# A change to a kernel

A Trainium2 kernel in Tile for eight cores. Each change is traced through the code before it is run; then its result is given, and at the end why.

## The inputs

From the reference program:

~~~python
D_MODEL = 2048
BATCH = 1
SEQ = 512
DEPTH = 1
CHUNK = 64
MEM_LEN = 256
EPS = 1e-6
GDN_HEAD_DIM = 128
GDN_WIDTH = D_MODEL // 2
GDN_HEADS = GDN_WIDTH // GDN_HEAD_DIM
CONV_WIDTH = 4
S5_WIDTH = D_MODEL // 2
S5_GROUP = 16
S5_GROUPS = S5_WIDTH // S5_GROUP
S5_STATE = 64
XA_HEADS = 4
XA_WIDTH = D_MODEL // 2
XA_HEAD_DIM = XA_WIDTH // XA_HEADS
N_BRANCHES = 3
IN_SPLITS = (3 * GDN_WIDTH, GDN_WIDTH, GDN_HEADS, GDN_HEADS, S5_WIDTH, S5_WIDTH, XA_WIDTH, XA_WIDTH, N_BRANCHES * D_MODEL)
kernel_name = 'hybrid_gdn_s5_memxattn_block'
_drawn_inputs = setup_float32
def setup_float32(seed: int = 0) -> dict:
    key = jax.random.key(0)
    ks = jax.random.split(key, 28)
    f32 = jnp.float32
    L, G, P = DEPTH, S5_GROUPS, S5_STATE
    def nrm(k, shape, scale):
        return jax.random.normal(k, shape, f32) * scale
    in_width = sum(IN_SPLITS)
    dt = jnp.exp(jax.random.uniform(ks[6], (L, GDN_HEADS), f32, math.log(1e-3), math.log(1e-1)))
    n_idx = jnp.arange(P, dtype=f32)
    return {
        'x': nrm(ks[0], (BATCH, SEQ, D_MODEL), 1.0),
        'mem': nrm(ks[1], (BATCH, MEM_LEN, D_MODEL), 1.0),
        'norm_g': 1.0 + nrm(ks[2], (L, D_MODEL), 0.02),
        'w_in': nrm(ks[3], (L, D_MODEL, in_width), D_MODEL ** -0.5),
        'conv_w': nrm(ks[4], (L, CONV_WIDTH, 3 * GDN_WIDTH), CONV_WIDTH ** -0.5),
        'gdn_a_log': jnp.log(jax.random.uniform(ks[5], (L, GDN_HEADS), f32, 1.0, 16.0)),
        'gdn_dt_bias': dt + jnp.log(-jnp.expm1(-dt)),
        'gdn_norm_g': 1.0 + nrm(ks[7], (L, GDN_HEAD_DIM), 0.02),
        's5_lambda_re': -0.5 + nrm(ks[8], (L, G, P), 0.01),
        's5_lambda_im': math.pi * n_idx + nrm(ks[9], (L, G, P), 0.01),
        's5_log_dt': jax.random.uniform(ks[10], (L, G), f32, math.log(1e-3), math.log(1e-1)),
        's5_b_re': nrm(ks[11], (L, G, P, S5_GROUP), (2 * S5_GROUP) ** -0.5),
        's5_b_im': nrm(ks[12], (L, G, P, S5_GROUP), (2 * S5_GROUP) ** -0.5),
        's5_c_re': nrm(ks[13], (L, G, S5_GROUP, P), (2 * P) ** -0.5),
        's5_c_im': nrm(ks[14], (L, G, S5_GROUP, P), (2 * P) ** -0.5),
        's5_d': nrm(ks[15], (L, S5_WIDTH), 1.0),
        's5_w_glu': nrm(ks[16], (L, S5_WIDTH, 2 * S5_WIDTH), S5_WIDTH ** -0.5),
        'mem_norm_g': 1.0 + nrm(ks[17], (L, D_MODEL), 0.02),
        'w_kv_mem': nrm(ks[18], (L, D_MODEL, 2 * XA_WIDTH), D_MODEL ** -0.5),
        'w_br_a': nrm(ks[19], (L, GDN_WIDTH, D_MODEL), GDN_WIDTH ** -0.5),
        'w_br_b': nrm(ks[20], (L, S5_WIDTH, D_MODEL), S5_WIDTH ** -0.5),
        'w_br_c': nrm(ks[21], (L, XA_WIDTH, D_MODEL), XA_WIDTH ** -0.5),
        'w_out': nrm(ks[22], (L, D_MODEL, D_MODEL), D_MODEL ** -0.5),
        'final_g': 1.0 + nrm(ks[23], (D_MODEL,), 0.02),
    }
def setup_float32(seed=0):
    import zlib
    import numpy as np
    out = dict(_drawn_inputs(seed))
    spreads = {}
    factors = {'norm_g': 5.057,
     'gdn_norm_g': 31.615,
     's5_lambda_re': 64.0,
     's5_lambda_im': 64.0,
     's5_log_dt': 64.0,
     's5_b_re': 64.0,
     's5_b_im': 64.0,
     's5_c_re': 64.0,
     's5_c_im': 64.0,
     'mem_norm_g': 8.0,
     'final_g': 8.274}
    for name, (base, spread) in spreads.items():
        noise = np.random.default_rng([zlib.crc32(name.encode()), seed]).standard_normal(out[name].shape)
        drawn = base * np.exp(spread * noise) if base else spread * noise
        out[name] = __import__('jax').numpy.asarray(drawn.astype(out[name].dtype))
    for name, factor in factors.items():
        out[name] = (out[name] * factor).astype(out[name].dtype)
    return out
def setup_inputs():
    return {k: jnp.asarray(v).astype(jnp.bfloat16) for k, v in setup_float32(0).items()}
~~~

## The kernel

This version passes the check below. Parts that the changes do not touch are left out, as marked.

~~~python
import numpy as np
import ml_dtypes
from concourse import bass, mybir
BF = mybir.dt.bfloat16
F32 = mybir.dt.float32
ALU = mybir.AluOpType
ACT = mybir.ActivationFunctionType
AX = ("core_a", "core_b", "hbm")
EPS = 1e-6
MAGIC = 12582912.0
DBG = False
SLACK = 0.45
TWO_PI = 6.283185307179586
def input_shard_spec():
    return {
        "gdn_a_log": (None, AX),
        "gdn_dt_bias": (None, AX),
        "s5_lambda_re": (None, AX, None),
        "s5_lambda_im": (None, AX, None),
        "s5_log_dt": (None, AX),
        "s5_b_re": (None, AX, None, None),
        "s5_b_im": (None, AX, None, None),
# ... lines 23 to 46 left out
def kernel(tc, ins, outs):
    nc = tc.nc
    T = nc.tensor
    clk = [0.0]
# ... lines 51 to 53 left out
    class Eng:
        def __init__(self, eng, key, base, per):
            self.eng, self.key, self.base, self.per = eng, key, base, per
        def __getattr__(self, name):
# ... lines 58 to 60 left out
            def call(*a, **k):
                n = 1
                for d in (a[0] if a else k["out"]).shape[1:]:
                    n *= d
                t = max(now[0], busy[self.key]) + self.base + n * self.per
                fn_ = a[2] if name == "activation" and len(a) > 2 else None
                if fn_ is not None and fn_ != ACT.Copy:
                    need = {ACT.Sin: 9, ACT.Ln: 5}.get(fn_, 0)
# ... lines 69 to 75 left out
    V = Eng(nc.vector, "V", 0.12, 0.001)
    S = Eng(nc.scalar, "S", 0.1, 0.0008)
    G = Eng(nc.gpsimd, "G", 0.48, 0.0012)
# ... lines 79 to 83 left out
    def pj(shape, name="pj", dt=F32):
        return ps.tile(shape, dt, name=name, tag="pj", bufs=3)
    def pt(shape, tag):
        return ps.tile(shape, F32, name="pj", tag=tag, bufs=2)
    held = {"tp": 0, "gd": 0}
    def free(tag):
        held[tag] -= 1
    def tp(shape, dt=F32, name="tp"):
        held["tp"] += 1
        return ps.tile(shape, dt, name=name, tag="tp", bufs=2)
    def gd(shape, dt=F32, name="gd"):
        held["gd"] += 1
        return ps.tile(shape, dt, name=name, tag="gd", bufs=2)
    def s5(shape, dt=F32, name="s5"):
        return ps.tile(shape, dt, name=name, tag="s5", bufs=1)
    def mm(out, lhsT, rhs, start=True, stop=True):
        n = 1
        for d in rhs.shape[1:]:
            n *= d
        clk[0] += max(n, 48) * 0.000516
        now[0] = max(now[0], clk[0] + 0.1)
        return T.matmul(out, lhsT=lhsT, rhs=rhs, start=start, stop=stop)
    def tr(out, in_, idn):
        clk[0] += 0.067
        now[0] = max(now[0], clk[0] + 0.1)
        return T.transpose(out, in_, idn)
    def bc(ap, shape):
        return ap.to_broadcast(shape)
    x = ins["x"][0]
    w_in = ins["w_in"][0]
    def f2(shape, dt, name):
        return sb.tile(shape, dt, name=name, tag="f2", bufs=8)
    def b1(shape, dt=BF, name="b1"):
        return sb.tile(shape, dt, name=name, tag="b1", bufs=16)
    g8 = lambda n: sb.tile([128, 8, 512], BF, name=n, tag="g8", bufs=6)
    uTk = [sb.tile([128, 8, 256], BF, name=f"uT{q}") for q in range(4)]
    gba = sb.tile([64, 8, 32], BF, name="gba")
    gm, gKV, gA, gY, gC, gB = g8("gm"), g8("gKV"), g8("gA"), g8("gY"), g8("gC"), g8("gB")
    ev, chains, pend = {}, [], []
    dq = [17.6]
    def gather(dst, src, key, dur=2.913):
        s = cc.sems[next(sem_i)]
        inc = cc.remote_dma_broadcast_einops(dst, src, remote_sem=s, repeat="R p f -> S p R f")
        cc.wait_inc(s, inc, acquire=[dst])
        dq[0] = max(dq[0], now[0] + 0.4) + dur
        ev[key] = dq[0] + 0.3
        if DBG: print("GATHER", key, round(now[0], 1), round(dq[0], 1))
    def loaded(key, dur):
        dq[0] = max(dq[0], now[0] + 1.5) + dur
        ev[key] = dq[0] + 0.9
        if DBG: print("LOAD", key, round(now[0], 1), round(dq[0], 1))
    def fence(ap):
        V.memset(ap, 0.0)
# ... lines 137 to 141 left out
    cb = sb.tile([128, cb_np.shape[1]], BF, name="cb")
    cbd = nc.inline_tensor(cb_np, name="cbc")
    ngr = sb.tile([32, 128], BF, name="ngr")
    xs = sb.tile([96, 2048], BF, name="xs", tag="xt", bufs=4)
    prow = sb.tile([32, 128], BF, name="prow")
    ldt2 = sb.tile([4, 2], BF, name="ldt2")
    T1 = sb.tile([128, 2, 8, 4, 2, 16], BF, name="T1", tag="xt", bufs=4)
    xm = sb.tile([128, 4, 512], BF, name="xm", tag="xt", bufs=4)
    Bd = sb.tile([128, 2, 4, 2, 16], BF, name="Bd")
    Kb = f2([128, 8, 128], BF, "Kb")
    pcv = sb.tile([32, 128], BF, name="pcv")
    warm = b1([128, 512], BF, "warm")
    pre = sb.tile([128, 2], F32, name="pre")
# ... lines 155 to 158 left out
    wba = sb.tile([128, 16, 16], BF, name="wba")
# ... lines 160 to 167 left out
    cf = sb.tile([128, cf_np.shape[1]], F32, name="cf")
# ... lines 169 to 171 left out
    bri = sb.tile([128, 2, 4, 16], BF, name="bri")
    cri = sb.tile([128, 2, 64], BF, name="cri")
# ... lines 174 to 178 left out
    def wload(col0, n, tag, bufs, src=w_in, name="w", key=None, dur=2.913, slot=None):
        w = slot if slot is not None else sb.tile([128, 16, n], BF, name=name, tag=tag, bufs=bufs)
        if key:
            fence(w[:, 0, 0:1])
        nc.sync.dma_start(out=w[:], in_=src[:, bass.ds(col0, n)].rearrange("(k p) n -> p k n", p=128))
        if key:
            loaded(key, dur)
        return w
    w1k, w2k = ("w128", 5), ("w256", 4)
    wk_ = wload(pid * 128 + 1024, 128, *w1k, name="wk_")
    wt_ = {"wq": sb.tile([128, 16, 128], BF, name="wq_", tag="w128", bufs=5)}
    def wq_load(h):
        nc.sync.dma_start(out=wt_["wq"][:, 8 * h:8 * h + 8, :],
                          in_=w_in[1024 * h:1024 * h + 1024, bass.ds(pid * 128, 128)].rearrange("(k p) n -> p k n", p=128))
    wq_load(0)
    conv_w = ins["conv_w"][0]
    one8 = sb.tile([128, 8], F32, name="one8")
# ... lines 196 to 199 left out
    al = sb.tile([128, 2], BF, name="al")
# ... lines 201 to 206 left out
    ones_bf = sb.tile([128, 1], BF, name="ones_bf")
    V.memset(ones_bf[:], 1.0)
    c128 = sb.tile([128, 1], BF, name="c128")
    V.memset(c128[:], 128.0)
    mh = sb.tile([128, 8], F32, name="mh")
    V.memset(mh[:], -0.5)
    pw = pj([128, 512], "warmp")
    gT = sb.tile([128, 32], F32, name="gT")
    ss = sb.tile([96, 2], F32, name="ss")
    rs = sb.tile([96, 1], F32, name="rs")
    xn = [f2([96, 1024], BF, f"xn{h}") for h in range(2)]
    sba = sb.tile([64, 8, 4], BF, name="sba")
    sm_ = b1([128, 16, 32], BF, "smem")
    sxs = []
    def start():
# ... lines 222 to 235 left out
        S.activation(xn[1][:], xs[:, 1024:2048], ACT.Copy, scale=rs[:])
        put("xn1", 0.0)
        now[0] = busy["V"]
        yield 1
# ... lines 240 to 264 left out
        for k in range(16):
            mm(pba[:], sxs[k // 4][:, k % 4, :], wba[:, k, :], k == 0, k == 15)
        put("t0", 0.1)
        yield 0.3
        pbv = pba[:].rearrange("p (q e) -> p e q", q=2)
# ... lines 270 to 273 left out
        for h in range(2):
            V.tensor_tensor(sm_[:, 8 * h:8 * h + 8, :], pxt[h][:, :, 64:96], bc(gT[:, 16 + 8 * h:24 + 8 * h].unsqueeze(2), [128, 8, 32]), ALU.mult)
        put("ba_sent", 0.0)
    def wslot():
        return sb.tile([128, 16, 128], BF, name="w128", tag="w128", bufs=5)
    uv = [t[:].rearrange("p r (k n) -> p r k n", k=4) for t in uTk]
    mv = gm[:].rearrange("p r (k n) -> p r k n", k=16)
    def u_all(k):
        return uv[k // 4][:, :, k % 4, :]
    def u_tile(k, t):
        return uv[k // 4][:, 2 * t:2 * t + 2, k % 4, :]
    ba = sb.tile([128, 4, 2], F32, name="ba")
    sm = lambda n, c, dt=F32: sb.tile([128, c], dt, name=n)
    def put(key, lat):
        if DBG: print("PUT", key, round(clk[0],1), round(now[0],1), {k: round(v,1) for k,v in busy.items()}, held)
        ev[key] = (now[0] if lat < 3 else now[0] + lat)
    def ok(key):
        if key[0] == "#":
            return held[key[1:]] < 2
        if key == "dma":
            return dq[0] <= clk[0] + 4.0
        return ev.get(key, 1e9) <= clk[0]
    def spawn(gen, lat, pr=5):
        chains.append([max(clk[0], now[0]) if lat < 2 else now[0] + lat, gen, pr])
        chains.sort(key=lambda c: c[2])
    def after(lat, fn):
        pend.append((max(now[0], clk[0]) + 0.05, fn))
    def run_pending():
        for item in sorted([i for i in pend if i[0] <= clk[0]], key=lambda i: i[0]):
            pend.remove(item)
            now[0] = clk[0]
            item[1]()
    def ready(c):
        if isinstance(c, tuple):
            return c[0] <= clk[0] and busy[c[1]] <= clk[0] + SLACK
        return ok(c) if isinstance(c, str) else c <= clk[0]
    def when(c):
        if isinstance(c, tuple):
            return max(c[0], busy[c[1]] - SLACK)
        if c == "dma":
            return dq[0] - 4.0
        return ev.get(c, 1e9) if isinstance(c, str) else c
    def step_chain():
        for c in chains:
            if ready(c[0]):
                now[0] = clk[0]
                r = next(c[1], None)
                if r is None:
                    chains.remove(c)
                else:
                    c[0] = r if isinstance(r, str) else now[0]
                    if isinstance(r, str) and r[0] == "@":
                        c[0] = (clk[0] if last[0] == r[1] else now[0] - 0.1, r[1])
                return True
        return False
    def run(dense):
        cur = []
        while dense or cur or chains or pend:
# ... lines 332 to 352 left out
            for d in dense:
                ts.append(max([ev.get(n, 1e9) for n in d[0]] or [0.0]))
            nxt = min(ts)
            assert nxt < 1e8, ("stuck", [c[0] for c in chains], [d[0] for d in dense])
            clk[0] = max(clk[0], nxt)
    def proj(w, rhs, c0, n, done, nk=16, chunk=1):
        def gen():
            p = pj([128, n])
            for k in range(nk):
                r = rhs(k)
                o = p[:].rearrange("p (r n) -> p r n", r=r.shape[1]) if len(r.shape) == 3 else p[:]
                mm(o, w()[:, k, c0:c0 + 128], r, k == 0, k == nk - 1)
                if k % chunk == chunk - 1 and k < nk - 1:
                    yield 1
            after(0.15, lambda: done(p))
        return gen
    s5v, gv, feat = {}, {}, {}
    clk[0] = now[0] = 9.4
    held.update(tp=0, gd=0)
    busy.update(V=12.1, S=12.3, G=14.3)
    def s5_pre():
        yield "par"
        par = sb.tile([128, 32], F32, name="par")
# ... lines 376 to 391 left out
        mg = sb.tile([128, 4, 9], F32, name="mg")
# ... lines 393 to 401 left out
        def frac(dst, src, tmp):
            V.tensor_scalar(tmp, src, MAGIC, MAGIC, ALU.add, ALU.subtract)
            V.tensor_tensor(dst, src, tmp, ALU.subtract)
# ... lines 405 to 412 left out
        ph = sb.tile([128, 2, 4, 73], F32, name="ph", tag="f2", bufs=8)
        pt = sb.tile([128, 2, 4, 73], F32, name="pt", tag="f2", bufs=8)
# ... lines 415 to 425 left out
        sc = sb.tile([128, 2, 4, 73], F32, name="sc")
# ... lines 427 to 437 left out
        Cb = sb.tile([128, 2, 2, 64], BF, name="Cb")
# ... lines 439 to 446 left out
        Ct = sb.tile([128, 2, 128], F32, name="Ct")
# ... lines 448 to 452 left out
        Pr, Pi = (sb.tile([128, 4, 9], F32, name=n) for n in ("Pr", "Pi"))
# ... lines 454 to 477 left out
        Bb = sb.tile([128, 2, 4, 16], F32, name="Bb")
# ... lines 479 to 510 left out
        LU = sb.tile([128, 2, 8, 128], BF, name="LU", tag="xt", bufs=4)
# ... lines 512 to 521 left out
        s5v["LU"] = LU
        put("LU", 0.0)
        E = sb.tile([128, 2, 4, 9, 32], BF, name="E", tag="xt", bufs=4)
        sh2 = [128, 2, 9, 32]
# ... lines 526 to 552 left out
        m8 = sb.tile([128, 2, 4, 64], F32, name="m8")
# ... lines 554 to 557 left out
        s5v.update(LU=LU, E=E, Kb=Kb, m8=m8, sc=sc, dcol=dcol)
        put("s5pre", 1.5)
    spawn(start(), 0.0, -1)
    spawn(s5_pre(), 0.0, 3.5)
    pcT = sb.tile([128, 32], F32, name="pcT")
    gn05 = sb.tile([128, 1], F32, name="gn05")
    zs = b1([128, 512], BF, "zsa")
    rqk = sb.tile([128, 8], F32, name="rqk")
    rq, rk = rqk[:, 0:4], rqk[:, 4:8]
    def conv_w_t():
        yield "u0"
        yield "#tp"
        pp = tp([128, 32], BF)
        tr(pp[:], pcv[:], ident[0:32, 0:32])
        yield 0.3
        yield "@V"
        V.tensor_copy(pcT[:], pp[:])
        free("tp")
        yield "@V"
        V.tensor_scalar(gn05[:], pcT[:, 12:13], 0.5, None, ALU.mult)
        put("pcT", 0.0)
    spawn(conv_w_t(), 0.5, 0)
    def conv(b, p):
        yield "pcT"
        pad = sb.tile([128, 515], BF, name=f"pad{b}", tag="pad", bufs=2)
# ... lines 583 to 603 left out
        if b == 2:
            put("v", 0.7)
            return
        yield 0.6
# ... lines 608 to 613 left out
        for c in range(4):
            mm(pnorm[:, c:c + 1], sq[:, c * 128:(c + 1) * 128], c128[:, 0:1] if b == 0 else ones_bf[:, 0:1])
        yield 0.2
        h = slice(4 * b, 4 * b + 4)
        yield "@V"
        V.tensor_scalar(rqk[:, h], pnorm[:], (512 if b == 0 else 4) * EPS, None, ALU.add)
        free("gd")
        yield "@G"
        G.tensor_tensor(rqk[:, h], rqk[:, h], mh[:, 0:4], ALU.pow)
        put("knorm" if b else "qnorm", 1.0)
    def decay():
        yield "ba"
# ... lines 626 to 700 left out
        gv.update(eg=eg, edm=edm, beta=beta, bv25=bv25, egr=egr)
        put("decay", 0.7)
        put("egr", 0.7)
    def gdn():
        yield "knorm"
# ... lines 706 to 710 left out
        edms = sb.tile([128, 4, 128], BF, name="edms", tag="b1", bufs=16)
# ... lines 712 to 720 left out
        def tok(src, nm):
            p = tp([128, 4, 128], BF)
            for c in range(4):
                tr(p[:, c, :], src[:, c * 128:(c + 1) * 128], ident)
            return p
        def scal(a):
            return bc(a.unsqueeze(2), [128, 4, 128])
        t4 = lambda n, dt=BF: sb.tile([128, 4, 128], dt, name=n, tag="b1", bufs=16)
# ... lines 729 to 759 left out
        U = t4("U")
# ... lines 761 to 764 left out
        def y2(n):
            return sb.tile([128, 2, 128], BF, name=n, tag="h2", bufs=12)
        sh2h = [128, 2, 128]
        YX = [None, None]
        def inverse(h):
            Y = y2("Y")
# ... lines 771 to 777 left out
            X = y2("X")
# ... lines 779 to 783 left out
            for li in range(6):
                Y, X = YX[h]
# ... lines 786 to 790 left out
                P = y2("P")
# ... lines 792 to 813 left out
                yield 0.5
            put(f"inv{h}", 0.0)
        spawn(inverse(0), 0.6, 0.8)
        spawn(inverse(1), 1.2, 0.8)
# ... lines 818 to 830 left out
        QK = t4("QK")
# ... lines 832 to 842 left out
        def Yc(c):
            return YX[c // 2][0][:, c % 2, :]
# ... lines 845 to 886 left out
        for c in range(4):
# ... lines 888 to 897 left out
            vn = sb.tile([128, 128], BF, name="vn", tag="vn", bufs=2)
# ... lines 899 to 902 left out
            if c < 3:
# ... lines 904 to 907 left out
                Sn = sb.tile([128, 128], BF, name="Sn", tag="Sn", bufs=2)
                if c:
                    yield "@V"
                    V.scalar_tensor_tensor(Sn[:], St[:], eg[:, 8 + c:9 + c], pS[:], ALU.mult, ALU.add)
                else:
                    yield "@V"
                    V.tensor_copy(Sn[:], pS[:])
# ... lines 915 to 922 left out
            S.activation(sb.tile([128, 128], BF, name="oj", tag="oj", bufs=2)[:], pO[:, c % 2], ACT.Square, accum_out=os4[:, c:c + 1])
            if c % 2:
                spawn(finish(c, pO), 0.6, 0.7)
    def s5_main():
        yield "LU"
        yield "xm"
        LU = s5v["LU"]
# ... lines 930 to 938 left out
        Vt = sb.tile([128, 2, 4, 64], F32, name="Vt", tag="f2", bufs=8)
# ... lines 940 to 955 left out
        gs = sb.tile([128, 2, 4, 64], F32, name="gs", tag="f2", bufs=8)
# ... lines 957 to 959 left out
        hp = sb.tile([128, 2, 4, 64], BF, name="hp")
# ... lines 961 to 999 left out
        ys = sb.tile([128, 512], F32, name="ys", tag="f2", bufs=8)
        yield "@V"
        V.scalar_tensor_tensor(ys[:], xb[:], dcol, pY5[:].rearrange("p n j -> p (n j)"), ALU.mult, ALU.add)
        y2 = sb.tile([128, 512], F32, name="y2", tag="f2", bufs=8)
# ... lines 1004 to 1013 left out
        yg = sb.tile([128, 512], BF, name="yg", tag="b1", bufs=16)
# ... lines 1015 to 1022 left out
    w2 = lambda n: sb.tile([128, 16, 256], BF, name=n, tag="w256", bufs=4)
    s_kv, s_q, s_zc = w2("wkv"), w2("wqa"), w2("wzc")
    uTh = sb.tile([128, 4, 4, 4, 64], BF, name="uTh", tag="w256", bufs=4)
    def u_half(k):
        return uTh[:, k // 4, :, k % 4, :]
    def m_all(k):
        return mv[:, :, k, :]
    def wbr_load(nm):
        w = sb.tile([128, 8, 256], BF, name=nm, tag="w128", bufs=5)
        fence(w[:, 0, 0:1])
        nc.sync.dma_start(out=w[:], in_=ins[nm][0].rearrange("(k p) n -> p k n", p=128))
        wt_[nm] = w
        loaded(nm, 1.57)
    fgb = sb.tile([128, 256], BF, name="fgb")
    def loads():
# ... lines 1038 to 1066 left out
        yield "q done"
        yield "dma"
        wgl = sb.tile([128, 8, 2, 128], BF, name="wgl", tag="w128", bufs=5)
        fence(wgl[:, 0, 0, 0:1])
        for q in range(2):
            nc.sync.dma_start(out=wgl[:, :, q, :], in_=ins["s5_w_glu"][0][:, bass.ds(pid * 128 + q * 1024, 128)].rearrange("(k p) n -> p k n", p=128))
            loaded("wgl", 1.456)
        wt_["gl"] = wgl
        yield "KVd"
        yield "dma"
        wt_["g0"] = wload(pid * 256 + 8208, 256, *w2k, name="wgt0", key="gw0", dur=3.15)
        yield "z done"
        yield "dma"
        wbr_load("w_br_a")
        yield "Qd"
        yield "dma"
        wt_["g2"] = wload(pid * 256 + 8208 + 4096, 256, *w2k, name="wgt2", key="gw2", dur=3.15)
        yield "v done"
        yield "xm"
        yield "dma"
        wbr_load("w_br_b")
        yield "dma"
        wbr_load("w_br_c")
        yield "ZCd"
        yield "dma"
        wt_["g1"] = wload(pid * 256 + 8208 + 2048, 256, *w2k, name="wgt1", key="gw1", dur=3.15)
        yield "dma"
        wo = sb.tile([128, 16, 256], BF, name="wo", tag="w256", bufs=4)
        fence(wo[:, 0, 0:1])
        nc.sync.dma_start(out=wo[:], in_=ins["w_out"][0].rearrange("(k p) n -> p k n", p=128))
        loaded("wo", 3.178)
        wt_["o"] = wo
        yield "dma"
        xr = f2([128, 4, 256], BF, "xr")
        wt_["xr"] = xr
        fence(xr[:, 0, 0:1])
        nc.sync.dma_start(out=xr[:], in_=x[:, bass.ds(pid * 256, 256)].rearrange("(t p) n -> p t n", p=128))
        nc.sync.dma_start(out=fgb[:], in_=ins["final_g"][:].unsqueeze(0).to_broadcast([128, 256]))
        loaded("xr", 1.0)
    spawn(loads(), 0.0, 2)
    kvs, qT, vm = (b1([128, 2, 256], BF, n) for n in ("kvs", "qT", "vm"))
    kv = f2([128, 2, 2, 256], BF, "kv")
    kT, vT = kv[:, 0], kv[:, 1]
    zcp = b1([128, 2, 256], F32, "zcp") if False else sb.tile([128, 2, 256], F32, name="zcp", tag="f2", bufs=8)
    oc = b1([128, 2, 256], BF, "oc")
    def kv_send():
        gather(gKV[:], kvs[:].rearrange("p a b -> p (a b)"), "gKV")
        yield "gKV"
        nc.sync.dma_start(out=kv[:].rearrange("p s a b -> p s (a b)"), in_=gKV[:, bass.ds(pair, 2), :])
        loaded("kv", 0.73)
        spawn(v_trans(), 1.0)
    def v_trans():
        yield "kv"
        yield "#tp"
        pvm = tp([128, 2, 256], BF)
        for m in range(2):
            for d in range(2):
                tr(pvm[:, m, d * 128:(d + 1) * 128], vT[:, d, m * 128:(m + 1) * 128], ident)
        yield 0.3
        yield "@S"
        S.copy(vm[:], pvm[:])
        free("tp")
        put("vm", 0.6)
    def attend():
        yield "vm"
        yield "#tp"
        psc = tp([128, 2, 256])
        for t in range(2):
            for d in range(2):
                mm(psc[:, t, :], qT[:, d, t * 128:(t + 1) * 128], kT[:, d, :], d == 0, d == 1)
        yield 0.3
        mx, nmx, sme = sm("mx", 2), sm("nmx", 2), sm("sme", 2)
        yield "@V"
        V.tensor_reduce(mx[:], psc[:], mybir.AxisListType.X, ALU.max)
        yield "@V"
        V.tensor_scalar(nmx[:], mx[:], -1.0 / 16, None, ALU.mult)
        yield 0.9
        pe = f2([128, 2, 256], F32, "pe")
        for t in range(2):
            yield "@S"
            S.activation(pe[:, t, :], psc[:, t, :], ACT.Exp, bias=nmx[:, t:t + 1], scale=1.0 / 16, accum_out=sme[:, t:t + 1])
        free("tp")
        yield 1.0
        yield "@V"
        V.reciprocal(sme[:], sme[:])
        pm = b1([128, 2, 256], BF, "pm")
        yield "@V"
        V.tensor_tensor(pm[:], pe[:], bc(sme[:].unsqueeze(2), [128, 2, 256]), ALU.mult)
        yield 0.9
        yield "#tp"
        ppT = tp([128, 2, 256], BF)
        for m in range(2):
            for t in range(2):
                tr(ppT[:, m, t * 128:(t + 1) * 128], pm[:, t, m * 128:(m + 1) * 128], ident)
        yield 0.3
        pmT = b1([128, 2, 256], BF, "pmT")
        yield "@S"
        S.copy(pmT[:], ppT[:])
        free("tp")
        yield "ZCd"
        yield 0.7
        yield "#tp"
        po = tp([128, 2, 256])
        for d in range(2):
            for m in range(2):
                mm(po[:, d, :], vm[:, m, d * 128:(d + 1) * 128], pmT[:, m, :], m == 0, m == 1)
        yield 0.2
        yield "@V"
        V.scalar_tensor_tensor(oc[:], po[:], 0.5, zcp[:], ALU.mult, ALU.mult)
        free("tp")
        gather(gC[:], oc[:].rearrange("p a b -> p (a b)"), "gC")
    def start_conv(b, key):
        def done(p):
            spawn(conv(b, p), 0.0, 1 if b else 2)
            put(key, 0.0)
        return done
    def z_done(p):
        tz = b1([128, 512], BF, "tza")
        S.activation(tz[:], p[:], ACT.Tanh, scale=0.5)
        def fin():
            V.scalar_tensor_tensor(zs[:], tz[:], 1.0, p[:], ALU.add, ALU.mult)
        after(0.6, fin)
        put("z done", 0.0)
    def xb_done(p):
        xb = f2([128, 512], F32, "xb")
        xbb = b1([128, 512], BF, "xbb")
        S.copy(xbb[:], p[:])
        S.copy(xb[:], p[:])
        s5v.update(xb=xb, xbb=xbb)
        def fin():
            for g in range(4):
                V.tensor_copy(xm[g * 32:g * 32 + 32, g, :], xbb[g * 32:g * 32 + 32, :])
            put("xm", 1.0)
        after(0.7, fin)
    def copy_to(dst, key=None, then=None):
        def done(p):
            S.copy(dst, p[:])
            if key:
                put(key, 0.0)
            if then:
                spawn(then(), 0.5)
        return done
    def zc_done(d):
        def done(p):
            tz = sb.tile([128, 256], BF, name="tzc", tag="tzc", bufs=2)
            S.activation(tz[:], p[:], ACT.Tanh, scale=0.5)
            def fin():
                V.scalar_tensor_tensor(zcp[:, d, :], tz[:], 1.0, p[:], ALU.add, ALU.mult)
                if d:
                    put("ZCd", 0.4)
            after(0.4, fin)
        return done
    def zb_done(p):
        tz = b1([128, 512], BF, "tzb")
        S.activation(tz[:], p[:], ACT.Tanh, scale=0.5)
        zb = f2([128, 512], F32, "zb")
        s5v["zb"] = zb
        def fin():
            V.scalar_tensor_tensor(zb[:], tz[:], 1.0, p[:], ALU.add, ALU.mult)
            put("zb", 0.6)
        after(0.6, fin)
    def glu0(p):
        tg = b1([128, 512], BF, "tg")
        S.activation(tg[:], p[:], ACT.Tanh, scale=0.25)
        def fin():
            zt = f2([128, 512], F32, "zt")
            V.scalar_tensor_tensor(zt[:], tg[:], 1.0, s5v["zb"][:], ALU.add, ALU.mult)
            s5v["zt"] = zt
            put("zt", 0.6)
        after(0.6, fin)
    def glu1(p):
        ob = b1([128, 512], BF, "ob")
        V.scalar_tensor_tensor(ob[:], p[:], 0.125, s5v["zt"][:], ALU.mult, ALU.mult)
        gather(gB[:], ob[:], "gB")
    out = outs[0][0]
    gt = sb.tile([128, 4, 3, 2, 128], BF, name="gt")
    mbt = sb.tile([128, 4, 2, 128], BF, name="mb")
    hb = [sb.tile([128, 129], F32, name=f"hb{t}") for t in range(3)] + [sb.tile([128, 256], BF, name="hb3")]
    sq3, gS3 = sb.tile([128, 2], F32, name="sq3"), sb.tile([128, 8, 2], F32, name="gS3")
    ep8, ep16 = sb.tile([128, 8], F32, name="ep8"), sb.tile([128, 16], F32, name="ep16")
    gCv = gC[:].rearrange("p r (d t) -> p r d t", d=2)
    tail = {}
    def open_tail():
        nonlocal coll, cc, sem_i
        coll.__exit__(None, None, None)
        tail["M"] = [sb.tile([128, 2, 8, 256], BF, name=f"gM{t}", tag="g8", bufs=6) for t in range(2)]
        tail["H"] = [sb.tile([128, 8, 129], F32, name=f"gH{t}", tag="xt", bufs=4) for t in range(3)]
        tail["H"].append(sb.tile([128, 2, 8, 128], BF, name="gH3", tag="xt", bufs=4))
        coll = tc.collective(replica_groups=groups, shared_outs=[t[:] for t in (*tail["M"], *tail["H"], gS3)], sems=11)
        cc, sem_i = coll.__enter__(), iter(range(11))
        V.memset(ep8[:, 0:8], 256 * EPS)
        V.memset(ep16[:], 128 * EPS)
    def gates(t, b):
        def gen():
            p = pj([128, 2, 128])
            for d in range(2):
                for k in range(16):
                    mm(p[:, d, :].rearrange("p (r n) -> p r n", r=2), wt_[f"g{b}"][:, k, d * 128:(d + 1) * 128], u_tile(k, t), k == 0, k == 15)
                    if k % 4 == 3:
                        if d and k == 15:
                            put(f"gi{t}{b}", 0.0)
                        yield 1
            def ev_():
                S.activation(gt[:, t, b], p[:], ACT.Tanh, scale=0.5)
                put(f"gt{t}{b}", 0.4)
            after(0.15, ev_)
        return gen
    mac = []
    def branches_ac(t):
        cs = slice(t * 128, t * 128 + 128)
        rhs = {0: lambda k: gA[:, k, cs],
               2: lambda k: gCv[:, (k // 2) * 2 + t // 2, k % 2, (t % 2) * 128:(t % 2) * 128 + 128]}
        def gen():
            if t % 2 == 0:
                mac.append(f2([128, 2, 2, 128], F32, "mac"))
            for d in range(2):
                p = pj([128, 2, 128])
                for i, b in enumerate((0, 2)):
                    for k in range(8):
                        mm(p[:, i, :], wt_[names[b]][:, k, d * 128:(d + 1) * 128], rhs[b](k), k == 0, k == 7)
                        if k % 4 == 3 and not (i and k == 7):
                            yield 1
                if d:
                    put(f"ai{t}", 0.0)
                yield 1
                def ev_(p=p, d=d):
                    tm = b1([128, 2, 128], F32, "tm")
                    V.scalar_tensor_tensor(tm[:], gt[:, t, 0:3:2, d, :], 1.0, p[:], ALU.add, ALU.mult)
                    V.tensor_tensor(mac[t // 2][:, t % 2, d, :], tm[:, 0], tm[:, 1], ALU.add)
                    if d:
                        put(f"ac{t}", 0.0)
                after(0.15, ev_)
        return gen
    names = ("w_br_a", "w_br_b", "w_br_c")
    def branch_b(t):
        cs = slice(t * 128, t * 128 + 128)
        def send(p, ds, key, dur):
            n = ds.stop - ds.start
            tm = b1([128, n, 128], F32, "tm")
            V.scalar_tensor_tensor(tm[:], gt[:, t, 1, ds], 1.0, p, ALU.add, ALU.mult)
            V.tensor_tensor(mbt[:, t, ds], tm[:], mac[t // 2][:, t % 2, ds], ALU.add)
            if "M" not in tail:
                open_tail()
            gather(tail["M"][t // 2][:, t % 2, :, 128 * ds.start:128 * ds.stop], mbt[:, t, ds].rearrange("p d n -> p (d n)"), key, dur)
        def gen():
            p = pt([128, 2, 128], "tp")
            for d in range(2):
                for k in range(8):
                    mm(p[:, d, :], wt_[names[1]][:, k, d * 128:(d + 1) * 128], gB[:, k, cs], k == 0, k == 7)
                if t == 3:
                    after(0.1, lambda d=d: send(p[:, d:d + 1, :], slice(d, d + 1), f"gM3{d}", 0.74))
                    yield 1
            yield 1
            if t < 3:
                after(0.15, lambda: send(p[:], slice(0, 2), f"gM{t}", 1.456))
        return gen
    def project(t):
        def gen():
            p = pt([128, 256], "gd")
            for k in range(16):
                mm(p[:], tail["M"][t // 2][:, t % 2, k // 2, (k % 2) * 128:(k % 2) * 128 + 128], wt_["o"][:, k, :], k == 0, k == 15)
                if k % 2 == 1 and k < 15:
                    yield 1
            def ev_():
                finish_cols(t, p, slice(0, 256), hb[t][:], tail["H"][t][:], 1.468, f"gH{t}")
                spawn(store(t), 0, 0)
            after(0.15, ev_)
        return gen
    def finish_cols(t, p, cs, hbt, dst, dur, key):
        n = cs.stop - cs.start
        last = t == 3
        hh = b1([128, n], F32, "hh")
        V.scalar_tensor_tensor(hh[:], p[:, 0:n], 0.5, wt_["xr"][:, t, cs], ALU.mult, ALU.add)
        t1 = now[0]
        acc = sq3[:, cs.start // 128:cs.start // 128 + 1] if last else hbt[:, n // 2:n // 2 + 1]
        S.activation(b1([128, n], BF, "hj")[:], hh[:], ACT.Square, accum_out=acc)
        t2, now[0] = now[0], t1
        V.scalar_tensor_tensor(hbt if last else hbt[:, 0:n // 2].bitcast(BF), hh[:], 2048 ** 0.5, fgb[:, cs], ALU.mult, ALU.mult)
        now[0] = max(now[0], t2)
        if last and cs.start:
            gather(gS3[:], sq3[:], "gS3", 0.05)
        gather(dst, hbt, key, dur)
    def project_last():
        for d in range(2):
            p = pt([128, 128], "tp")
            for k in [*range(0, 16, 2), *range(1, 16, 2)]:
                mm(p[:], tail["M"][1][:, 1, k // 2, (k % 2) * 128:(k % 2) * 128 + 128], wt_["o"][:, k, d * 128:d * 128 + 128], k == 0, k == 15)
            after(0.1, lambda p=p, d=d: finish_cols(3, p, slice(128 * d, 128 * d + 128), hb[3][:, 128 * d:128 * d + 128],
                                                    tail["H"][3][:, d], 0.74, f"gH3{d}"))
            yield 1
        spawn(store(3), 0, 0)
    def store(t):
        gH = tail["H"][t]
        gb = gH[:].bitcast(BF) if t < 3 else gH
        fs, fj = sb.tile([128, 1], F32, name="fs", tag="fs", bufs=4), sb.tile([128, 16], F32, name="fj", tag="fj", bufs=2)
        if t < 3:
            yield f"gH{t}"
            V.scalar_tensor_tensor(fj[:, 0:8], gH[:, :, 128], 1.0, ep8[:, 0:8], ALU.mult, ALU.add, accum_out=fs[:])
        else:
            yield "gS3"
            V.scalar_tensor_tensor(fj[:], gS3[:].rearrange("p r d -> p (r d)"), 1.0, ep16[:], ALU.mult, ALU.add, accum_out=fs[:])
        G.tensor_tensor(fs[:], fs[:], mh[:, 0:1], ALU.pow)
        yield 1.0
        if t == 3:
            yield "gH30"
            yield "gH31"
        if t < 3:
            t0 = max(now[0], busy["V"])
            V.tensor_scalar(gb[:, 0:6, 0:256], gb[:, 0:6, 0:256], fs[:], None, ALU.mult)
            busy["V"] = t0 + 0.6
            now[0] = clk[0]
            S.activation(gb[:, 6:8, 0:256], gb[:, 6:8, 0:256], ACT.Copy, scale=fs[:])
            loaded(f"out{t}", 1.556)
            nc.sync.dma_start(out=out[t * 128:(t + 1) * 128, :].rearrange("p (r n) -> p r n", r=8), in_=gb[:, :, 0:256])
            return
        fin = sb.tile([128, 8, 256], BF, name="fin", tag="g8", bufs=6)
        fv = fin[:].rearrange("p r (d n) -> p d r n", d=2)
        ov = out[384:512, :].rearrange("p (r n) -> p r n", r=8)
        V.tensor_scalar(fv[:, :, 0:6], gb[:, :, 0:6, 0:128], fs[:], None, ALU.mult)
        S.activation(fv[:, :, 6:8], gb[:, :, 6:8, 0:128], ACT.Copy, scale=fs[:])
        nc.sync.dma_start(out=ov[:, 0:6], in_=fin[:, 0:6])
        S.dma_start(out=ov[:, 6:8], in_=fin[:, 6:8])
    spawn(decay(), 1, 0.5)
    spawn(gdn(), 1, 0.8)
    spawn(s5_main(), 1, 3.6)
    for key, at in (("warm", 9.4),  ("x", 12.8), ("par", 13.4)):
        ev[key] = at
    w = lambda k: (lambda: wt_[k])
    wgl_ = [lambda q=q: wt_["gl"][:, :, q, :] for q in range(2)]
    gyk = lambda k: gY[:, k, :]
    def kq():
        ps_ = [pj([128, 512]) for _ in range(2)]
        for q in range(4):
            clk[0] = max(clk[0], ev[f"u{q}"])
            for i, w_ in enumerate((wk_, wt_["wq"])):
                if i and q == 2:
                    clk[0] = max(clk[0], ev["wq2"])
                for k in range(4 * q, 4 * q + 4):
                    mm(ps_[i][:].rearrange("p (r n) -> p r n", r=8), w_[:, k, :], u_all(k), k == 0, k == 15)
                    if k < 15:
                        yield 1
                if q == 3:
                    p = ps_[i]
                    after(0.15, (lambda i=i, p=p: start_conv(1 - i, "kq"[i] + " done")(p)))
                    yield 1
    def warm0():
        while clk[0] < ev.get("u0", 1e9) - 0.25:
            mm(pw[:, 0:256], warm[:, 0:128], warm[:, 0:256])
            clk[0] += 0.08
            yield 1
    dense = [
        (["warm"], warm0),
        (["u0"], kq),
        (["wz"], proj(w("wz"), u_all, 0, 512, z_done)),
        (["wxb"], proj(w("wxb"), u_all, 0, 512, xb_done)),
        (["wv"], proj(w("wv"), u_all, 0, 512, start_conv(2, "v done"))),
        (["gY", "zb"], proj(wgl_[1], gyk, 0, 512, glu0, nk=8), 1),
        (["gY", "zb"], proj(wgl_[0], gyk, 0, 512, glu1, nk=8), 1),
    ]
    def b_task(t):
        dense.append((["gB", f"ai{t}", f"gi{t}1", "w_br_b"], branch_b(t), 1))
    def ac_task(t):
        dense.append((["gA", "gC", f"gi{t}0", f"gi{t}2", "w_br_c"], branches_ac(t)) + ((1,) if t == 3 else ()))
    def pr_task(t):
        need = [f"gM{t}"] if t < 3 else ["gM30", "gM31"]
        dense.append((need + ["wo", "xr"], project(t) if t < 3 else project_last) + ((1,) if t < 2 else ()))
    for t in range(4):
        b_task(t)
    pr_task(0)
    pr_task(1)
    for t in range(4):
        ac_task(t)
    dense += [
        (["wK", "gm"], proj(w("kv"), m_all, 0, 256, copy_to(kvs[:, 0, :]))),
        (["wK"], proj(w("kv"), m_all, 128, 256, copy_to(kvs[:, 1, :], "KVd", kv_send))),
        (["wQ"], proj(w("q"), u_half, 0, 256, copy_to(qT[:, 0, :]))),
        (["wQ"], proj(w("q"), u_half, 128, 256, copy_to(qT[:, 1, :], "Qd", attend))),
        (["wZ"], proj(w("zc"), u_half, 0, 256, zc_done(0))),
        (["wZ"], proj(w("zc"), u_half, 128, 256, zc_done(1))),
        (["wzb"], proj(w("zb"), u_all, 0, 512, zb_done)),
    ]
    def gate_tasks(t, bs):
        for b in bs:
            dense.append(([f"gw{b}"], gates(t, b)))
    for t, bs in ((0, (0, 2, 1)), (1, (0, 2, 1)), (2, (0, 2, 1)), (3, (0, 2, 1))):
        gate_tasks(t, bs)
    for t in range(2, 4):
        pr_task(t)
    run(dense)
    coll.__exit__(None, None, None)
    man.__exit__(None, None, None)
    es.close()
~~~

## The check

Each version is built for the chip and then run in the instruction-level simulator with its race detector on. The run must end, and the outputs must be finite and agree with the reference within bounds. A version can fail by a data race, a semaphore race, a deadlock, NaN or inf, wrong values, a read of memory that it has not written, or a refusal by the build. The simulator fills memory that was never written with NaN and refuses most reads of bytes that still belong to an earlier tile. Tile gives a tile its slot at its first write; tiles of one tag take their slots in the order in which the code first writes them, while other ready work may be reordered; a deadlock over slots is found when the kernel is built. The race detector takes semaphore waits and drains, with what follows from them, as order. Queue order serves between TensorE's matmuls and transposes, except in the row-tile case below; on another engine it does not order a compute instruction's write after an earlier compute instruction's read, whatever the distance. It also counts as data races, when nothing orders them, two engines on one PSUM bank and 32-partition quadrant, reads included; two matmuls from different row tiles of one tiling mode into one bank and quadrant; and two Pool instructions in which different Q7 cores both read or both write the same 16 partitions, the cores being counted from each operand's start partition. A wait on an engine's compute instruction covers its earlier compute instructions. Most reads of SBUF or PSUM bytes last written under another tensor's name are refused, padding included.

## Change 1, to the kernel above

~~~diff
--- before.py
+++ after.py
@@ -1264,8 +1264,9 @@
                     mm(p[:, d, :].rearrange("p (r n) -> p r n", r=2), wt_[f"g{b}"][:, k, d * 128:(d + 1) * 128], u_tile(k, t), k == 0, k == 15)
                     if k % 4 == 3:
                         if d and k == 15:
-                            put(f"gi{t}{b}", 0.0)
-                        yield 1
+                            ev[f"gi{t}{b}"] = clk[0]
+                        else:
+                            yield 1
             def ev_():
                 S.activation(gt[:, t, b], p[:], ACT.Tanh, scale=0.5)
                 put(f"gt{t}{b}", 0.4)
@@ -1286,16 +1287,14 @@
                         mm(p[:, i, :], wt_[names[b]][:, k, d * 128:(d + 1) * 128], rhs[b](k), k == 0, k == 7)
                         if k % 4 == 3 and not (i and k == 7):
                             yield 1
-                if d:
-                    put(f"ai{t}", 0.0)
-                yield 1
                 def ev_(p=p, d=d):
                     tm = b1([128, 2, 128], F32, "tm")
                     V.scalar_tensor_tensor(tm[:], gt[:, t, 0:3:2, d, :], 1.0, p[:], ALU.add, ALU.mult)
                     V.tensor_tensor(mac[t // 2][:, t % 2, d, :], tm[:, 0], tm[:, 1], ALU.add)
-                    if d:
-                        put(f"ac{t}", 0.0)
                 after(0.15, ev_)
+                if d:
+                    ev[f"ai{t}"] = clk[0]
+                yield 1
         return gen
     names = ("w_br_a", "w_br_b", "w_br_c")
     def branch_b(t):
@@ -1344,6 +1343,7 @@
         V.scalar_tensor_tensor(hbt if last else hbt[:, 0:n // 2].bitcast(BF), hh[:], 2048 ** 0.5, fgb[:, cs], ALU.mult, ALU.mult)
         now[0] = max(now[0], t2)
         if last and cs.start:
+            ev["fin"] = clk[0]
             gather(gS3[:], sq3[:], "gS3", 0.05)
         gather(dst, hbt, key, dur)
     def project_last():
@@ -1361,6 +1361,8 @@
         fs, fj = sb.tile([128, 1], F32, name="fs", tag="fs", bufs=4), sb.tile([128, 16], F32, name="fj", tag="fj", bufs=2)
         if t < 3:
             yield f"gH{t}"
+            if t == 2:
+                yield "fin"
             V.scalar_tensor_tensor(fj[:, 0:8], gH[:, :, 128], 1.0, ep8[:, 0:8], ALU.mult, ALU.add, accum_out=fs[:])
         else:
             yield "gS3"
~~~

### Trace

1. Hunks in order.
   - `gates`: at `d and k == 15` the line `put(f"gi{t}{b}", 0.0)` becomes `ev[...] = clk[0]`, and the final `yield 1` goes. Touches key gi, tag pj (bufs=3) and the time at which `ev_` is queued.
   - `branches_ac`: `after(0.15, ev_)` moves ahead of the ai key and the yield; ai becomes `clk[0]`; `put(f"ac{t}")` goes. Touches pj, tm (b1), mac (f2).
   - `finish_cols`: new key `ev["fin"]` before the gS3 gather.
   - `store`: for t == 2, `yield "fin"` follows `gH2`. Touches fj, fs, gH2 by emission order only.
   No shape, index, bank, semaphore or operand is altered; all four hunks steer the Python-side order of emission.

2. `gates`, loop by hand. For d=0, k=3, 7, 11, 15 yield as before. For d=1, k=3, 7, 11 yield. At d=1, k=15 the key is set with no yield, control falls to `after(0.15, ev_)`, and the generator ends. `proj` ends the same way (`k < nk - 1` guards its yield), so the unseen dispatch in `run` already meets generators that end straight after their last matmul. All 32 matmuls are still emitted, with start at k=0 and stop at k=15 for each d.

3. Can a reader of `gt` now be emitted before its writer? `after` queues at `max(now, clk) + 0.05`, and `branches_ac` needs gi{t}0 and gi{t}2. The old code set gi, yielded, and only later queued `ev_`; the new code queues `ev_` before any consumer can be picked. The ac reader is queued after 16 matmuls of 128 columns, 16 × 0.066 = 1.06 in model time. The key is now `clk` rather than `now`, so a consumer may start slightly sooner.

4. That loosening is worth a test: `step_chain` and `run_pending` set `now[0] = clk[0]`, so a queued time made with a `now` far ahead could sort after a later consumer. The inversion needs a lead of over about one unit at the queueing moment, then a reset. Chain operations marked "@V" or "@S" start only within SLACK 0.45 of the engine being free, which holds most leads to that plus one operation. The dispatch lines are left out, so the lead cannot be computed for every trip; no printed line shows an inversion.

5. `branches_ac`, first trip t=0: d=0 emits 16 matmuls, queues `ev_` for d=0, yields; d=1 does likewise, queues `ev_`, then sets ai0, yields and ends. The defaults `p=p, d=d` bind each pass. Before, ai was visible before `ev_` was queued; now the write of `mac` is queued first.
   The reader `send` is queued after another 16 matmuls (1.06) for t<3, and after 8 (0.53) for t=3, d=0. This last is the narrowest margin. `ev_` for t=3 falls at about clk + 0.15 when `now` is led only by `mm`, ahead of 0.53 + 0.15. It closes for that ordinary lead; a larger lead remains the residual risk.

6. Was `ac{t}` awaited? The printed needs include gi, ai, gA, gC, gB, gM and weights. No printed yield or dense entry names ac, so its removal strands nothing visible.

7. pj slots: three buffers, and each pj tile of `gates` and `branches_ac` takes over a unit of model time in matmuls. Evictions are queued earlier than before, so a pj tile's last reader is emitted no later relative to later tiles. Nothing new holds a slot.

8. `fin`: who sets it? `finish_cols(3, ..., slice(128,256))`, from `project_last` with d=1, where `last and cs.start` is true. `project_last` needs gM30, gM31, wo and xr; none comes from `store(2)`. Its PSUM uses tag tp, its scratch b1; `store(2)` holds neither. Hence no cycle. `yield "fin"` begins with neither "#" nor "@", so `ok` reads `ev.get("fin", 1e9)`, and the queued item keeps a finite time for `run`.

9. Does the later `store(2)` disturb anything? gH2 has its own xt tile and the gather's `acquire` precedes the read. fj, with bufs=2, takes its slot at its first write, after the yields, and its only write is the accumulating operation, so either order of stores 2 and 3 is legal. Semaphores: gM 0, 1, 2, 30, 31 make 5, gH 0, 1, 2 make 3, gS3, gH30, gH31 make 3, total 11 = `sems=11`, unchanged.

10. Engine-side order: Tile derives dependencies from the emitted accesses, so moved emission keeps its own waits. The riskiest access is `send` reading `mac` for t=3; `after(0.15, ev_)` placed before `ev[f"ai{t}"]` closes it in the ordinary case. The forecast is a pass, with a small chance of an unwritten read through an inverted queue.

Verdict before the run: it passes the check (chance of passing: 83 in 100).

### Result

The version passed the check.

## Why change 1 passed

A near version read memory that it had not written, or went out of bounds:

~~~text
concourse.bass_interp.WorkerFailure: Worker process crashed during simulation: 1 (exit code 1), 2 (exit code 1), 3 (exit code 1), 4 (exit code 1), 5 (exit code 1), 6 (exit code 1), 7 (exit code 1), 8 (exit code 1)
Worker 1 raised RuntimeError: Attempt to read data for sbuf tensor mac_1655 (id: 253) accessed memory that's potentially conflicting with
- Kb_124 (line 115, id: 25)
(The other workers' errors are in this exception's `raised`, and on stderr.)
~~~

From that version to this one:

~~~diff
--- before.py
+++ after.py
@@ -1266,5 +1266,6 @@
                         if d and k == 15:
                             ev[f"gi{t}{b}"] = clk[0]
-                        yield 1
+                        else:
+                            yield 1
             def ev_():
                 S.activation(gt[:, t, b], p[:], ACT.Tanh, scale=0.5)
@@ -1287,14 +1288,12 @@
                         if k % 4 == 3 and not (i and k == 7):
                             yield 1
-                if d:
-                    ev[f"ai{t}"] = clk[0]
-                yield 1
                 def ev_(p=p, d=d):
                     tm = b1([128, 2, 128], F32, "tm")
                     V.scalar_tensor_tensor(tm[:], gt[:, t, 0:3:2, d, :], 1.0, p[:], ALU.add, ALU.mult)
                     V.tensor_tensor(mac[t // 2][:, t % 2, d, :], tm[:, 0], tm[:, 1], ALU.add)
-                    if d:
-                        put(f"ac{t}", 0.0)
                 after(0.15, ev_)
+                if d:
+                    ev[f"ai{t}"] = clk[0]
+                yield 1
         return gen
     names = ("w_br_a", "w_br_b", "w_br_c")
~~~

The rule comes from the message and the check's text: most reads of bytes that still belong to an earlier tile are refused. Tile builds dependencies from the order of emission, so the write of `mac` in `ev_` must be emitted before the read of `mac` in `send`. `mac` has tag f2, as `Kb` has, and takes its slot only at its first write.

In the near version `ev[f"ai{t}"] = clk[0]` and `yield 1` stood before `after(0.15, ev_)`. The key opened `branch_b(t)` while `ev_` was not yet queued. A scheduler that switched there could run `branch_b(t)` and `send` first. The read of `mac` then met the slot's old bytes: the message names `mac_1655` conflicting with `Kb_124`. The message does not name the reading instruction, but every line after `mac = []` is printed, and there only `send` reads `mac`.

Here `after(0.15, ev_)` precedes the key, so the write is already pending when `branch_b(t)` becomes eligible, and `send` is queued only after further matmuls. Likewise the `else` before `yield 1` in `gates` lets `ev_` be queued before control returns, so `gt` is queued for writing before `branches_ac` can be picked. The original kernel used `put`, whose key is `now[0]`, at least `clk[0]`, which delayed eligibility.

On a chip. No chip run of this version is shown, and a pass in the simulator leaves that open.

The trace in hindsight. The forecast was right. Step 5 decided it: `ev_` is queued before the key lets `branch_b` in. The products 1.06 and 0.53 are right: 16 and 8 matmuls of 128 columns at 0.000516 a column. Step 5 is false in one point: 0.53 is not the narrowest margin for `mac`. For t=3, d=0 `send` reads only the d=0 half of `mac`, whose `ev_` was queued 16 matmuls before the key, so 24 matmuls or about 1.59 lie between. The narrowest margin for `mac` is 1.06, for the d=1 half. The 0.53 can apply only to `gt` with b=1, which that `send` also reads and which `gates(3, 1)` queues. The verdict does not turn on this. Steps 2 and 4 rested on the left-out dispatch in `run`; step 4 left open a queue inversion caused by a large lead of `now[0]`. The pass settles that no such inversion made a refused read on this build; it does not prove the margin for other schedules. Step 8's order of `store(2)` after `fin` also built and ran.

To carry over. When a Tile kernel's emission order is steered by a Python scheduler, check that the closure writing a tile is queued before the generator yields with the key that admits its reader already set.
